# A change to a kernel

A Trainium2 kernel in Tile. Each change is traced through the code before it is run; then its result is given, and at the end why.

## The inputs

From the reference program:

~~~python
D_MODEL = 1024
BATCH = 1
SEQ = 1024
DEPTH = 2
N_META = 16
NORM_EPS = 1e-6
SSM_D_INNER = 2 * D_MODEL
SSM_HEAD_DIM = 64
SSM_HEADS = SSM_D_INNER // SSM_HEAD_DIM
SSM_GROUPS = 4
SSM_HEADS_PER_GROUP = SSM_HEADS // SSM_GROUPS
SSM_STATE = 128
SSM_CONV = 4
SSM_CHUNK = 256
SSM_CONV_DIM = SSM_D_INNER + 2 * SSM_GROUPS * SSM_STATE
SSM_IN_DIM = SSM_D_INNER + SSM_CONV_DIM + SSM_HEADS
SB_HEAD_DIM = 64
SB_HEADS = D_MODEL // SB_HEAD_DIM
SB_WIDTH = SB_HEADS * SB_HEAD_DIM
SB_Q_BLOCK = 128
D_FF = 256 * ((8 * D_MODEL // 3 + 255) // 256)
FFN_CONV = 3
kernel_name = 'hybrid_ssd_stickbreaking_yoco'
_drawn_inputs = setup_inputs
def setup_inputs(seed: int = 0) -> dict:
    key = jax.random.key(seed)
    ks = jax.random.split(key, 32)
    n_a = DEPTH // 2
    n_b = DEPTH - n_a
    f32 = jnp.float32
    def nrm(k, shape, scale):
        return jax.random.normal(k, shape, f32) * scale
    def gain(k, shape):
        return 1.0 + 0.02 * jax.random.normal(k, shape, f32)
    dt0 = jnp.exp(jax.random.uniform(ks[6], (n_a, SSM_HEADS), f32, np.log(1e-3), np.log(1e-1)))
    dt_bias = dt0 + jnp.log(-jnp.expm1(-dt0))
    return {
        'x': jax.random.normal(ks[0], (BATCH, SEQ, D_MODEL), f32),
        'meta_tokens': nrm(ks[1], (N_META, D_MODEL), 1.0),
        'ssd_norm': gain(ks[2], (n_a, D_MODEL)),
        'ssd_w_in': nrm(ks[3], (n_a, D_MODEL, SSM_IN_DIM), D_MODEL ** -0.5),
        'ssd_conv_w': nrm(ks[4], (n_a, SSM_CONV, SSM_CONV_DIM), SSM_CONV ** -0.5),
        'ssd_conv_b': nrm(ks[5], (n_a, SSM_CONV_DIM), 0.02),
        'ssd_dt_bias': dt_bias,
        'ssd_a_log': jnp.log(jax.random.uniform(ks[7], (n_a, SSM_HEADS), f32, 1.0, 16.0)),
        'ssd_d_skip': jax.random.uniform(ks[8], (n_a, SSM_HEADS), f32, 0.5, 1.5),
        'ssd_gate_norm': gain(ks[9], (n_a, SSM_D_INNER)),
        'ssd_w_out': nrm(ks[10], (n_a, SSM_D_INNER, D_MODEL), SSM_D_INNER ** -0.5),
        'kv_norm': gain(ks[11], (D_MODEL,)),
        'w_kv': nrm(ks[12], (D_MODEL, 2 * SB_WIDTH), D_MODEL ** -0.5),
        'sb_norm': gain(ks[13], (n_b, D_MODEL)),
        'sb_w_q': nrm(ks[14], (n_b, D_MODEL, SB_WIDTH), D_MODEL ** -0.5),
        'sb_w_o': nrm(ks[15], (n_b, SB_WIDTH, D_MODEL), SB_WIDTH ** -0.5),
        'ffn_norm': gain(ks[16], (DEPTH, D_MODEL)),
        'ffn_w_up': nrm(ks[17], (DEPTH, D_MODEL, 2 * D_FF), D_MODEL ** -0.5),
        'ffn_conv_w': nrm(ks[18], (DEPTH, FFN_CONV, 2 * D_FF), FFN_CONV ** -0.5),
        'ffn_conv_b': nrm(ks[19], (DEPTH, 2 * D_FF), 0.02),
        'ffn_w_down': nrm(ks[20], (DEPTH, D_FF, D_MODEL), D_FF ** -0.5),
        'final_norm': gain(ks[21], (D_MODEL,)),
    }
def setup_inputs(seed=0):
    import zlib
    import numpy as np
    out = dict(_drawn_inputs(seed))
    spreads = {}
    factors = {'ssd_gate_norm': 3.409,
     'kv_norm': 6.223,
     'sb_norm': 8.0,
     'ffn_norm': 3.678,
     'ffn_conv_b': 3.706,
     'final_norm': 2.754}
    for name, (base, spread) in spreads.items():
        noise = np.random.default_rng([zlib.crc32(name.encode()), seed]).standard_normal(out[name].shape)
        drawn = base * np.exp(spread * noise) if base else spread * noise
        out[name] = jnp.asarray(drawn.astype(out[name].dtype))
    for name, factor in factors.items():
        out[name] = (out[name] * factor).astype(out[name].dtype)
    return out
~~~

## The kernel

This version passes the check below. Parts that the changes do not touch are left out, as marked.

~~~python
from contextlib import ExitStack
from itertools import cycle, islice
import concourse.bass as bass
import concourse.tile as tile
from concourse import mybir
from concourse._compat import with_exitstack
F32 = mybir.dt.float32
F32R = mybir.dt.float32r
AF = mybir.ActivationFunctionType
ALU = mybir.AluOpType
P = 128
D = 1024
KD = D // P
META = 16
SEQ = 1024
L = META + SEQ
EPS = 1e-6
CB = 116
CH = [(c * CB, min(CB, L - c * CB)) for c in range(9)]
TT = [(0, 348), (348, 348), (696, 344)]
TW = 352
# ... lines 22 to 28 stand in the diff
    def __init__(self, at, lead):
        self.at, self.lead = at, lead
        self.n = L - at
        self.half, self.tile = self.n // 2, self.n // 4
        self.wide = [(t, self.tile) for t in (0, self.tile)] if self.half > 512 else [(0, self.half)]
    def span(self, j):
        a = self.lead if j == 0 else 0
        return self.tile * j - a, self.tile + a
    def part(self, x):
        a = self.lead if x == 0 else 0
        return self.half * x - a, self.half + a
FFN = Tokens(0, 0), Tokens(META, HB)
# ... lines 41 to 47 left out
PAIRS = 8
# ... lines 49 to 73 left out
def pieces(eng, out, x, y, op):
# ... lines 75 to 80 left out
    for a in range(0, n, step):
        c = slice(a, min(a + step, n))
        done.append(eng.tensor_tensor(out[:, c], x[:, c], y[:, c], op=op))
    return done
class Trunk:
    def __init__(self, ctx, tc, a):
        self.tc, self.nc, self.a = tc, tc.nc, a
        nc = self.nc
        self.cp = ctx.enter_context(tc.tile_pool(name="cp", bufs=1))
        self.qp = ctx.enter_context(tc.tile_pool(name="qp", bufs=NQ))
        self.tmps = ctx.enter_context(tc.tile_pool(name="up", bufs=8))
        self.wp = ctx.enter_context(tc.tile_pool(name="wp", bufs=3))
        self.mp = ctx.enter_context(tc.tile_pool(name="mp", bufs=2, space=bass.MemoryType.PSUM))
        self.sp = ctx.enter_context(tc.tile_pool(name="sp", bufs=SMB, space=bass.MemoryType.PSUM))
        self.dp = ctx.enter_context(tc.tile_pool(name="dp", bufs=1, space=bass.MemoryType.DRAM))
# ... lines 96 to 100 left out
    def nm(self, s):
        self.n += 1
        return f"{s}_{self.n}"
    def Q(self, s, dt=F32):
        return self.qp.tile([P, QW], dt, tag="Q", name=self.nm(s))
    def tmp(self, s):
        return self.tmps.tile([P, TW], F32, tag="U", name=self.nm(s))
    def mm(self, s="mm"):
        return self.mp.tile([P, 512], F32, tag="mm", name=self.nm(s))
    def sm(self, s="sm"):
        return self.sp.tile([P, 512], F32, tag="sm", name=self.nm(s))
    def lg(self, s="lg"):
        return self.lp.tile([P, 512], F32, tag="lg", name=self.nm(s), bufs=LGB)
    def lg2(self, s="lg"):
        return self.lp.tile([P, 2, 512], F32, tag="lg", name=self.nm(s), bufs=1)
    def two_banks(self):
        return self.tc.tile_pool(name="lp", bufs=1, space=bass.MemoryType.PSUM)
    def ex(self, s="ex"):
        return self.sp.tile([P, 512], F32, tag="ex", name=self.nm(s), bufs=1)
    def small(self, s):
        return self.cp.tile([P, 4], F32, tag=s, name=self.nm(s), bufs=4)
    def par(self, name, i=0, w=1):
        o, _ = _PAR[name]
        if name == "ssd_norm":
            return self.first[:, i : i + w]
        return self.params[:, o + i : o + i + w]
    def consts(self):
        nc, cp = self.nc, self.cp
        self.params = cp.tile([P, NPAR], F32, tag="params", name="params")
        self.first = cp.tile([P, KD], F32, tag="first", name="first")
        nc.gpsimd.dma_start(self.first, self.a["params"][:, :KD])
# ... lines 132 to 137 left out
        self.ones = cp.tile([P, P], F32, tag="ones", name="ones")
        nc.vector.memset(self.ones, 1.0)
        self.eps = cp.tile([P, 1], F32, tag="eps", name="eps")
        nc.vector.memset(self.eps, EPS)
        self.half_eps = cp.tile([P, 1], F32, tag="half_eps", name="half_eps")
        nc.vector.memset(self.half_eps, -0.5 * EPS)
# ... lines 144 to 151 left out
        w32 = self.wp.tile([P, 1024], F32, tag="w32", name=self.nm("w32"))
# ... lines 153 to 165 left out
    def mm3(self, out, wh, wl, uh, ul, first, last, joins=False, tie=None):
        mm = self.nc.tensor.matmul
        self.behind(mm(out, wh, uh, start=first, stop=False, skip_group_check=joins), tie, "behind the sums of squares")
        mm(out, wh, ul, start=False, stop=False, skip_group_check=joins)
# ... lines 170 to 190 left out
        ps = self.sm("ms")
# ... lines 192 to 196 left out
        nc.scalar.activation(y, y, AF.Exp, scale=-0.5)
# ... lines 198 to 236 left out
        rows = [h[k][:, s0 : s0 + n] for k in range(KD)]
# ... lines 238 to 248 left out
        ps = self.project(w, u, j, 0, bank=bank)
# ... lines 250 to 252 left out
    def parts(self, t, u, s0, n, g, eng=None):
        nc = self.nc
        h, l = (x[:, HALO + s0 : HALO + s0 + n] for x in u)
        if g is None:
            nc.scalar.activation(h, t, AF.Copy)
            eng.tensor_tensor(l, t, h.bitcast(F32), op=ALU.subtract)
        else:
            hi = nc.scalar.activation(h, t, AF.Copy, scale=g)
            return hi, nc.vector.scalar_tensor_tensor(l, t, g, h.bitcast(F32), op0=ALU.mult, op1=ALU.subtract)
    def project(self, w, u, j, halo, m=P, kb=KD, bank=None):
        s0, n = TT[j]
        ps = (bank or self.mm)("pj")
# ... lines 265 to 269 left out
    def conv(self, ps, out, n, taps, halo, wcol, bcol, between=lambda: None, tie=None):
        nc = self.nc
        o = halo - taps + 1
        nc.scalar.activation(out, ps[:, o : o + n], AF.Identity, scale=wcol(0), bias=bcol)
        between()
        for i in range(1, taps):
            ins = nc.vector.scalar_tensor_tensor(out, ps[:, o + i : o + i + n], wcol(i), out, op0=ALU.mult, op1=ALU.add)
            self.behind(ins, tie, "behind the forms")
    def load_x(self, pool, mx, first):
        nc, a = self.nc, self.a
        H = HEADS
# ... lines 281 to 285 left out
        xs = []
# ... lines 287 to 297 left out
        w32 = self.wp.tile([P, 1024], F32, tag="w32", name="w32_0")
        nc.sync.dma_start(w32, first)
        w0 = [self.wp.tile([P, 1024], F32R, tag=t, name=self.nm(t)) for t in ("wh", "wl")]
        wdt = self.wp.tile([P, 1024], F32, tag="w32", name="wdt")[:, : KD * H]
# ... lines 302 to 314 left out
        made = {}
# ... lines 316 to 328 left out
        def scale(c, parts, tie=None):
# ... lines 330 to 347 left out
        def tile(j):
            a, b, c = range(3 * j, 3 * j + 3)
            if j == 0:
                square(a, None)
                square(b, None)
            factors(j, 0, 2)
            if j == 0:
                square(c, self.last_exp)
            scale(a, [(nc.vector, 0, D)])
            factors(j, 2, 1)
            scale(b, [(nc.scalar if j else nc.vector, 0, D)], None if j else self.first_factor)
            if j == 0:
                self.behind(nc.scalar.activation(w0[0], w32, AF.Copy), self.last_exp, "behind the factors")
                pieces(nc.gpsimd, w0[1], w32, w0[0].bitcast(F32), ALU.subtract)
            scale(c, [(nc.vector, 0, D // 2), (nc.scalar, D // 2, D)])
            transposed(j, range(KD // 2))
            if j < 2:
                hi, lo = made[j, KD // 2 - 1]
                square(a + 3, hi)
                square(b + 3, lo)
            transposed(j, range(KD // 2, KD))
            if j < 2:
                square(c + 3, made[j, KD - 1][0])
# ... lines 371 to 415 left out
        for i, ps in enumerate(banks):
# ... lines 417 to 438 left out
        ps = (bank or (self.ex if f % 3 == 2 else self.mm))("acc")
# ... lines 440 to 449 left out
    def dt_path(self, ps, heads, cp):
        nc, a = self.nc, self.a
        H, C = HEADS, 9 * HEADS
        aneg = heads[:, 1]
        G = 3 * H
        rows = self.tmp("rows")
        nc.gpsimd.memset(rows[:G, TT[2][1] : 3 * CB], 0.0)
        for j, (_, n) in enumerate(TT):
# ... lines 458 to 466 left out
        bias = heads[:CB, 0].unsqueeze(1).to_broadcast([CB, 9, H])
# ... lines 468 to 470 left out
        nc.scalar.activation(e, e, AF.Exp, scale=-1.0)
# ... lines 472 to 480 left out
        last = self.cols[:CB, 0, 8]
# ... lines 482 to 508 left out
        def tile(w, j):
            s0, n = TT[j]
            ps = self.project(w, u, j, HALO, bank=self.ex if j == 2 else None)
            t = out[0][:, s0 : s0 + n]
            self.conv(ps, t, n, 4, HALO, lambda i: self.par("ssd_conv_w", cv * 4 + i), self.par("ssd_conv_b", cv), self.settle)
            self.open.append(lambda: self.behind(nc.scalar.activation(t, t, AF.Silu), self.silu_tie, "behind the factors"))
        return self.a["w_in"][col // P], tile
    def in_group(self, u, g, out):
        def block(col, cv):
            row = []
            src, tile = self.in_block(u, col, cv, row)
            def first(w, j):
                if j == 0:
                    row.append(self.Q("xbc"))
                    out.append(row[0])
                tile(w, j)
            return src, first
        return [block(DI + (4 * g + q) * P, 4 * g + q) for q in range(4)] + [
            block(2 * DI + g * P, 16 + g), block(2 * DI + (GROUPS + g) * P, 20 + g)]
    def gate_group(self, u, g, x, acc, later):
        nc = self.nc
        tt = nc.vector.tensor_tensor
        def block(q):
            def tile(w, j):
                s0, n = TT[j]
                ps = self.project(w, u, j, 0, bank=self.ex if j == 2 else None)
                z = self.tmp("z")
                nc.scalar.activation(z[:, :n], ps[:, :n], AF.Silu)
                self.settle()
                later(j, lambda: product(j, z))
            def product(j, z):
                s0, n = TT[j]
                xq = x[q][:, s0 : s0 + n]
                tt(xq, xq, z[:, :n], op=ALU.mult)
                self.open.append(lambda: square(j, z))
            def square(j, z):
                s0, n = TT[j]
                nc.scalar.activation(z[:, :n], x[q][:, s0 : s0 + n], AF.Square)
                if q == 0:
                    acc[j] = z
                elif q == 1:
                    nc.vector.scalar_tensor_tensor(acc[j][:, :n], acc[j][:, :n], EPS * (DI // GROUPS) / P, z[:, :n], op0=ALU.add, op1=ALU.add)
                else:
                    tt(acc[j][:, :n], acc[j][:, :n], z[:, :n], op=ALU.add)
            return self.a["w_in"][4 * g + q], tile
# ... lines 554 to 574 left out
        nc.scalar.activation(y, s, AF.Ln, scale=1.0 / width)
        nc.scalar.activation(y, y, AF.Exp, scale=-0.5)
# ... lines 577 to 614 left out
        dk = pool.tile([P, 1024], F32, tag="D", name=self.nm("D"))
# ... lines 616 to 676 left out
        py = self.sm("y")
# ... lines 678 to 692 left out
    def mixer(self, mx):
# ... lines 694 to 703 left out
        with self.tc.tile_pool(name="ssd", bufs=3) as pool:
# ... lines 705 to 708 left out
            def later(j, f):
                if 3 * j + 2 < len(done):
                    f()
                else:
                    waiting.append((j, f))
# ... lines 714 to 721 left out
            for n, _ in enumerate(group, 3):
                if n % 3 == 2:
                    next(dt, None)
                if n == 14:
                    w0 = self.load_w(blocks[0][0], D)
            work = self.stream(blocks, w0)
            E = mybir.EngineType
            with self.tc.manual_schedule(engines={E.PE, E.DVE, E.Activation, E.Pool}):
                ahead = self.ssd_decays(0, rows[0][5], 0, pool)
                dk, ce = next(ahead)
                for g in range(GROUPS):
# ... lines 733 to 735 left out
                    for c in range(9):
                        if g == c == 0:
                            next(work)
                            given = 1
                        for _ in ahead:
                            pass
                        begun = False
                        ops = self.ssd_front(g, x, bt, ct, c, dk, pool)
                        now = dk, ce
                        for _ in range(sum(share[: c + 1]) - given):
                            next(work)
                            if not begun:
# ... lines 748 to 750 left out
                                dk, ce = next(ahead)
                            else:
                                next(ahead, None)
                            given += 1
                        state = self.ssd_back(g, x, c, *now, *ops, state, pool)
                        if g == 3:
                            done.append(c)
# ... lines 758 to 763 left out
                next(work)
                r = [self.tmp("r0") for _ in TT]
                for t, (s0, n) in zip(r, TT):
                    self.nc.sync.dma_start(t[:, :n], self.gr_d[0:1, s0 : s0 + n].to_broadcast([P, n]))
                y0 = y0, [self.Q("yh", F32R) for _ in y0]
                for j in range(3):
                    self.split_y(0, *y0, j, r[j])
                    next(work, None)
                for _ in work:
                    pass
        return rows[3][:4], yd, list(zip(y0[1], y0[0]))
# ... lines 775 to 779 left out
    def split_y(self, g, y, hi, j, r):
        nc = self.nc
        s0, n = TT[j]
        for q in range(4):
            lo, h, t = y[q][:, s0 : s0 + n], hi[q][:, s0 : s0 + n], self.tmp("t")[:, :n]
            nc.vector.scalar_tensor_tensor(t, lo.bitcast(F32), self.par("gate_norm", 4 * g + q), r[:, :n], op0=ALU.mult, op1=ALU.mult)
            nc.scalar.activation(h, t, AF.Copy)
            nc.vector.tensor_tensor(lo, t, h.bitcast(F32), op=ALU.subtract)
    def out_proj(self, y3, yd, ops, pool):
# ... lines 789 to 791 left out
        rows = {}
        for g in range(3):
            if g:
# ... lines 795 to 800 left out
                ops = list(zip(hi, y))
            for f in range(KD):
# ... lines 803 to 808 left out
                for s0, n in TT:
                    self.accumulate(h, f, s0, n, lambda i, f: (w[0][:, i * P : i * P + P], w[1][:, i * P : i * P + P]), ops, HB, next(banks), new=g == 0)
                for k in ADDS.get((g, f), ()):
                    self.add_rows(h[k], rows.pop(k))
        half = lambda x: [self.split_half(y3[q][:, L // 2 * x : L // 2 * (x + 1)], "y") for q in range(4)]
        first = half(0)
        ws = [self.load_wd(a["w_out"][12 + i], i < 2) for i in range(4)]
        return self.enter_ffn(0, h, [(ws, lambda: first), (ws, lambda: half(1))], pool)
    def load_wd(self, src, row):
        return self.load_w(src, D, out=[self.Q("w", F32R) for _ in range(2)] if row else None)
    def enter_ffn(self, layer, h, last, pool):
        nc, g = self.nc, FFN[layer]
        FN, S = g.tile, g.half
        r = self.rp.tile([P, QW], F32, tag="r", name=self.nm("r"))
        if not g.lead:
            nc.gpsimd.tensor_copy(r[:, :HB], self.zero[:, :HB])
        d = self.dp.tile([KD, P, g.n], F32, tag=f"hm{layer}", name=f"hm{layer}")
        banks = cycle((self.mm, self.lg, self.ex, self.mm, self.lg))
        ms, made = {}, {}
        def operands(x):
            made[x] = last[x][0], last[x][1]()
        def tile(j, work):
            ws, ops = made[j // 2]
# ... lines 832 to 852 stand in the diff
        def form_tiles():
            out = {}
# ... lines 855 to 860 stand in the diff
                    nc.gpsimd.memset(x.bitcast(F32)[:, HB + 2 * FN : 2 * FW], 0.0)
                both = [tuple(x[:, k % 2 * 2 * FW : k % 2 * 2 * FW + HB + 2 * FN] for x in wide[k // 2]) for k in range(KD // 2)]
                out[1] = [tuple(x[:, : HB + FN] for x in hl) for hl in both]
                out[5] = [tuple(x[:, FN :] for x in hl) for hl in both]
                return both
            return out, own, wide
        def store(j, m=1):
            c, n = FN * j, FN * m
            for k in range(KD):
                nc.sync.dma_start(d[k, :, c : c + n], h[k][:, HB + c : HB + c + n])
        self.after_factors = None
# ... lines 872 to 879 stand in the diff
            yield
            nc.tensor.matmul(ms[0][:, : g.span(0)[1]], self.ones, sums, start=True, stop=True)
            factors(0)
            yield
            yield from islice(work, 3)
        tile(1, first(self.squares))
        factors(1)
        store(1)
        for j in (2, 3):
            tile(j, work)
            factors(j)
        self.after_factors, self.after_sums = self.last_factor, self.last_ms
        store(2, 2)
        for _ in work:
            pass
        return d, ws0, forms, rest()
# ... lines 896 to 911 stand in the diff
        K = range(KD // 2)
        out, own, wide = tiles
        s = slice(2 * FN * t, 2 * FN * t + N2)
        new = slice(s.start + HB * t, s.stop)
        b1, b2 = [h[k][:, s] for k in K], [h[k + KD // 2][:, s] for k in K]
        b11, b12, b21, b22 = [[b[:, c] for b in rows] for rows in (b1, b2) for c in (slice(0, N), slice(FN, N2))]
        def product(ks, part):
# ... lines 919 to 925 stand in the diff
                low = nc.vector.tensor_tensor(hl[1], x, hl[0].bitcast(F32), op=ALU.subtract)
                if t:
                    self.behind(hi, last[0], "behind the factors and the form in front")
# ... lines 929 to 956 stand in the diff
            product(range(KD // 2, KD), 0)
            yield
            both = wide()
            parts(*columns(both, b2, slice(0, N)))
            yield
            product(K, 1)
            yield
# ... lines 964 to 984 stand in the diff
        H = D // 2
        tt = lambda out, x, y, op: pieces(nc.gpsimd, out, x, y, op)
        g, v = (self.wp.tile([P, 1024], F32, tag="w32", name=self.nm("w32")) for _ in range(2))
        nc.sync.dma_start(g, a["w_up"][layer, b])
        nc.sync.dma_start(v, a["w_up"][layer, KF + b])
        x, y = (pool.tile([P, QW], F32, tag="x32", name=self.nm("x32"), bufs=2) for _ in range(2))
        def parts(t, n, own, place=None):
            p, tags = (pool, ("fh", "fl")) if own else (self.wp, ("wh", "wl"))
            hi, lo = place or [p.tile([P, 1024], F32R, tag=tag, name=self.nm(tag)) for tag in tags]
            high = nc.scalar.activation(hi[:, :n], t, AF.Copy)
            if b == 1 and not own and n == D:
                self.behind(high, self.after_factors, "behind the factors")
                for c in (slice(0, n // 2), slice(n // 2, n)):
                    self.first_low = nc.vector.tensor_tensor(lo[:, c], t[:, c], hi[:, c].bitcast(F32), op=ALU.subtract)
                    self.behind(self.first_low, self.last_low, "behind the forms")
            else:
                if b == 1:
                    self.behind(high, self.last_high, "behind the forms")
                tt(lo[:, :n], t, hi[:, :n].bitcast(F32), op=ALU.subtract)
            return hi, lo
        f1 = parts(g, D, False)
        yield
        tt(x[:, :H], v[:, :H], v[:, H:], op=ALU.add)
        tt(x[:, H:D], x[:, :H], g[:, :H], op=ALU.subtract)
        f2 = parts(x[:, :D], D, True)
        tt(y[:, :H], g[:, :H], v[:, :H], op=ALU.subtract)
        tt(y[:, H:D], g[:, H:], x[:, H:D], op=ALU.subtract)
        f3 = parts(y[:, :D], D, True)
        place = None
        if b == 0:
            f4 = self.wp.tile([P, 1024], F32R, tag="w32", name=self.nm("f4"))
            place = f4[:, :H], f4[:, H:]
        f4 = parts(v[:, H:], H, False, place)
        yield [(*f1, 0), (*f1, H), (*f2, H), (*f2, 0), (*f3, 0), (*f3, H), (*f4, 0)]
    def up(self, layer, w0, forms, rest, pool):
        nc = self.nc
        tt = nc.vector.tensor_tensor
        FN = FFN[layer].tile
# ... lines 1023 to 1029 stand in the diff
                    c = slice(c0 + k * P, c0 + k * P + P)
                    self.mm3(ps[:, :N], wh[:, c], wl[:, c], *forms[t][0][i][k], start and k == 0, k == KD // 2 - 1, not start, self.after_sums if late is not None and i and k == 0 else None)
                return ps
            def conv(x, i, c):
                o = self.tmp("c")
                self.conv(x, o[:, :FN], FN, 3, HB, lambda q: self.par(cw, (KF * i + b) * 3 + q), self.par(cb, KF * i + b), tie=None if late is None else self.first_low)
                if i == 0:
                    nc.scalar.activation(o[:, :FN], o[:, :FN], AF.Silu)
                return o
# ... lines 1039 to 1067 stand in the diff
            yield
            product(6, y, False)
            run(lambda: done(made["g0"], conv(y, 1, 0), 2 * t))
            yield
        turn = cycle((0, 0, 1))
        for b in range(KF):
# ... lines 1074 to 1088 stand in the diff
                for _ in t:
                    if late:
                        late.pop(0)()
        return d
    def down(self, layer, gd, hd, pool, after, each=None):
        nc, a = self.nc, self.a
        FN, S, H = FFN[layer].tile, FFN[layer].half, D // 2
        wide = FFN[layer].wide
        tt = nc.vector.tensor_tensor
        pt = lambda out, x, y, op: pieces(nc.gpsimd, out, x, y, op)
        ADD, SUB = ALU.add, ALU.subtract
        half = lambda j: slice(S - S * j, 2 * S - S * j)
# ... lines 1101 to 1105 left out
        def pair(t, w):
            return t[:, : 2 * w].rearrange("p (q c) -> p q c", q=2)
        class Set:
# ... lines 1109 to 1111 left out
            def load_g(me, i, j):
                me.b[i, j] = pair(self.Q("b"), QW // 2)[:, :, :S]
                nc.sync.dma_start(me.b[i, j], gd[NW * i + me.k : NW * i + me.k + 2, :, half(j)].rearrange("q p c -> p q c"))
            def load_w(me, j, i):
                p, tag = next(me.tags)
                t = p.tile([P, QW if tag == "x32" else 1024], F32, tag=tag, name=self.nm("w"))[:, :D]
                nc.sync.dma_start(t.rearrange("p (q c) -> p q c", q=2), a["w_down"][layer, NW * i + me.k : NW * i + me.k + 2, :, H * j : H * j + H].rearrange("q p c -> p q c"))
                me.w[j, i] = t
            def operands(me, i):
                b, w = me.b, me.w
                b11, b12, b21, b22 = b[0, 0], b[0, 1], b[1, 0], b[1, 1]
                a11, a12, a21, a22 = w[0, 0], w[0, 1], w[1, 0], w[1, 1]
                a = {7: (a21, a11, a21, SUB), 6: (a21, a22, a21, SUB), 5: (a11, a11, a21, ADD), 3: (a21, a12, a21, SUB)}.get(i)
                b = {7: (b12, b22, b12, SUB), 6: (b11, b11, b12, ADD), 5: (b12, b22, b11, SUB), 4: (b11, b21, b11, SUB)}.get(i)
                for x, n in ((a, 2), (b, 1)):
                    if x:
                        d = tt(*x[:3], op=x[3])
                        behind_low(d, n)
                        if x is b and i == 4 and 5 in adds:
                            behind(d, adds[5][(me.k % 4 + 1) * len(adds[5]) // 4 - 1], "behind the sums of the product in front")
                        if i == 7:
                            behind(d, self.last_up, "behind the up projection")
                x, y = {1: (b11, a11), 7: (b12, a21), 6: (b11, a21), 5: (b12, a11), 3: (b22, a21), 4: (b11, a22), 2: (b21, a12)}[i]
                gh, gl = (pair(self.Q(z, F32R), QW // 2)[:, :, :S] for z in ("gh", "gl"))
                wh, wl = (self.wp.tile([P, 1024], F32R, tag=z, name=self.nm(z)) for z in ("wh", "wl"))
                copied[:] = [nc.scalar.activation(wh, y, AF.Copy)]
                split[:] = pt(wl, y, wh.bitcast(F32), op=SUB)[-1:]
                self.last_copy = nc.scalar.activation(gh, x, AF.Copy)
                lows.append(tt(gl, x, gh.bitcast(F32), op=SUB))
                return gh, gl, wh, wl
        kinds = (self.mm, self.sm, self.lg, self.sm, self.mm, self.sm, self.lg, self.ex)
        def part(ps, op, f, t, first):
            gh, gl, wh, wl = op
            for q in range(2):
                s0, n = wide[t]
                c, e = slice(q * H + f * P, q * H + f * P + P), slice(s0, s0 + n)
                self.mm3(ps[:, :n], wh[:, c], wl[:, c], gh[:, q, e], gl[:, q, e], first and q == 0, not first and q == 1)
        ahead, token_lows = None, []
        def sums():
            for todo in SUMS:
                for f in range(4):
                    for x, y in todo:
                        total = tt(acc[x, f], acc[x, f], acc[y, f], op=ADD)
                        behind(total, self.last_add, "behind the products")
                        if ahead:
                            behind(total, ahead, "behind the plain rows' low parts")
# ... lines 1158 to 1176 left out
        def add(i, f, t, ps, first):
            s0, n = wide[t]
            x = acc[i, f][:, s0 : s0 + n]
            if first and i in (1, 5, 6, 7):
                nc.scalar.activation(x, ps[:, :n], AF.Copy)
            else:
                self.last_add = tt(x, x, ps[:, :n], op=ADD)
                if not first:
                    adds.setdefault(i, []).append(self.last_add)
        rows = range(2 * NW, KF)
        ws, us = [], {}
        def fetch(b):
            w32 = self.wp.tile([P, 1024], F32, tag="w32", name=self.nm("w32"))
            nc.sync.dma_start(w32, a["w_down"][layer, b])
            return w32
        def weights(w32, hi, lo):
            high = nc.scalar.activation(hi, w32, AF.Copy)
            behind(high, copied[-1], "behind the copies in front")
            low = pt(lo, w32, hi.bitcast(F32), op=SUB)
            behind(low[0], split[-1], "behind the low parts in front")
            copied.append(high)
            split.append(low[-1])
            ws.append((hi, lo))
        def tokens(x):
            us[x] = []
            for b in rows:
# ... lines 1203 to 1205 left out
                high = nc.scalar.activation(hi, lo.bitcast(F32), AF.Copy)
                low = tt(lo, lo.bitcast(F32), hi.bitcast(F32), op=SUB)
                token_lows.append(low)
# ... lines 1209 to 1215 left out
        own = lambda: (pool.tile([P, 1024], F32R, tag=z, name=self.nm(z)) for z in ("fh", "fl"))
        common = lambda: (self.wp.tile([P, 1024], F32R, tag=z, name=self.nm(z)) for z in ("wh", "wl"))
        plan = [(r, i, x) for r in range(len(rounds)) for i in PRODUCTS for x in range(2)]
        made = {}
# ... lines 1220 to 1226 left out
        for m in range(0, len(plan), 2):
            r, i, _ = plan[m]
            last = r + 1 == len(rounds)
# ... lines 1230 to 1287 left out
    def heads(self, u, p, pool):
        nc, a = self.nc, self.a
        class Pair:
# ... lines 1291 to 1293 left out
            def load(me, kind):
# ... lines 1295 to 1300 left out
                w32 = self.wp.tile([P, 1024], F32, tag="w32", name=self.nm("w32"))
# ... lines 1302 to 1304 left out
                def scale():
                    v = w32.rearrange("p (k c) -> p k c", k=KD)
                    pieces(nc.gpsimd, v, v, self.par(gain, 0, KD).unsqueeze(2).to_broadcast([P, KD, P]), ALU.mult)
                def parts():
                    me.w[kind] = wh, wl = [self.wp.tile([P, 1024], F32R, tag=t, name=self.nm(t)) for t in ("wh", "wl")]
                    nc.scalar.activation(wh, w32, AF.Copy)
                    pieces(nc.gpsimd, wl, w32, wh.bitcast(F32), ALU.subtract)
# ... lines 1312 to 1351 left out
            def stack(me, j, q):
# ... lines 1353 to 1359 left out
                for a, own in enumerate((slice(0, 64), slice(64, P))):
                    t, hi, lo = out[a]
                    nc.vector.tensor_tensor(lo[own], q[own, :n], hi[own].bitcast(F32), op=ALU.subtract)
                    both = t[:, : 2 * TW].bitcast(F32).rearrange("p (i c) -> p i c", i=2)[:, :, :n]
                    nc.sync.dma_start(both[64 - 64 * a : P - 64 * a], both[own])
                me.qd[j] = [x[1:] for x in out]
            def place(me):
# ... lines 1367 to 1380 left out
        for j, (s0, _) in enumerate(TT):
# ... lines 1382 to 1398 left out
        ps = self.lg2()
# ... lines 1400 to 1436 left out
    def values(self, p, visit, wt, v, o, od):
        nc = self.nc
        first, last = visit[0], visit[-1]
# ... lines 1440 to 1457 left out
    def attention(self, u, pool, hd):
        od = self.dp.tile([PAIRS, 2, P, L], F32, tag="o_d", name="o_d")
# ... lines 1460 to 1466 left out
        turns, ready, wts, os, late, chores = [], [], {}, {}, [], []
        behind = self.o_blocks(hd, od)
        self.unit_bank = self.mm
        def flush(n):
# ... lines 1471 to 1475 left out
            if len(turns) > n:
# ... lines 1477 to 1481 left out
                if jj == 0 and i == visit[-1]:
                    ready.append((p, visit))
        first = pairs[0]
        for kind in "kqv":
            for f in first.load(kind):
                f()
        for kind, j, bank in (("k", 0, self.mm), ("q", 0, self.mm), ("k", 1, self.sm), ("q", 1, self.ex)):
            for h in range(2):
                for f in first.half(kind, j, h, bank):
# ... lines 1491 to 1495 left out
        for p in range(PAIRS):
            prev = None
            for n, (i, jj) in enumerate(steps):
                if jj == i // 3:
                    prev = [None]
                now = {0: pairs[p], -1: pairs[p + 1]} if p + 1 < PAIRS else {0: pairs[p]}
                bt = self.weigh(i, jj, now[0].qd[i // 3], now[0].ks, prev, pool)
                todo, late = late, []
                now[0].place()
                if p == 0 and n < 2:
                    first.half("v", 0, n)
                if p + 1 == PAIRS:
                    if n in ends:
                        *what, parts = ends[n]
                        late += now[0].half(*what, parts=parts)
                    if n >= BEHIND:
                        next(behind)
                for own, pair in now.items():
                    if p + 1 < PAIRS and (own, n) in halves:
                        late += pair.half(*halves[own, n])
                for f in todo:
                    late += f() or []
# ... lines 1518 to 1520 left out
                for own, pair in now.items():
                    if (own, n) in loads:
                        chores += pair.load(loads[own, n])
                flush(LAG)
                turns.append((p, i, jj, bt))
        both = self.lg2("acc")
        banks = iter([lambda s, a=a: both[:, a] for a in range(2)])
        self.unit_bank = lambda s: next(banks, self.mm)(s)
        self.adds = []
        while turns or ready:
            next(behind)
            next(behind)
# ... lines 1533 to 1536 left out
        return od, behind
    def fetch_o(self, od, p, x):
        g = FFN[1]
        s0, m = g.part(x)
        t = self.Q("o", F32R)
        both = t.rearrange("p (y c) -> p y c", y=2)[:, :, :m]
        self.nc.sync.dma_start(both.bitcast(F32), od[p, :, :, g.at + s0 : g.at + s0 + m].rearrange("y p c -> p y c"))
        return both[:, 0], both[:, 1]
    def o_blocks(self, hd, od):
        nc, a, g = self.nc, self.a, FFN[1]
        at, n, K = g.at - g.lead, g.n + g.lead, PAIRS // 2
        self.ho = h = [None] * KD
        ws, rows = {}, [None, None]
        def fetch_w(f):
            ws[f] = self.wp.tile([P, 1024], F32, tag="w32", name=self.nm("w32"))
            nc.sync.dma_start(ws[f][:, : K * P], a["w_o_f"][f][:, : K * P])
        def parts(f):
            w32 = ws[f][:, : K * P]
            wh, wl = (self.wp.tile([P, 1024], F32R, tag=t, name=self.nm(t))[:, : K * P] for t in ("wh", "wl"))
            nc.scalar.activation(wh, w32, AF.Copy)
            pieces(nc.gpsimd, wl, w32, wh.bitcast(F32), ALU.subtract)
            ws[f] = wh, wl
# ... lines 1559 to 1561 left out
        def unit(f, j):
            w = ws[f]
            self.accumulate(h, f, *g.span(j), lambda i, f: tuple(x[:, i * P : i * P + P] for x in w), rows[j // 2], HB, self.unit_bank, g.part(j // 2)[0])
        rows[0] = [self.fetch_o(od, p, 0) for p in range(K)]
# ... lines 1566 to 1568 left out
        parts(0)
        yield
        parts(1)
# ... lines 1572 to 1576 left out
        rows[1] = [self.fetch_o(od, p, 1) for p in range(K)]
# ... lines 1578 to 1585 left out
        parts(2)
# ... lines 1587 to 1590 left out
        for x, (f, j) in enumerate(order):
            if x % 4 == 2 and x // 4 + 3 < KD:
                parts(x // 4 + 3)
                if x // 4 + 4 < KD:
                    fetch_w(x // 4 + 4)
                    fetch_h(x // 4 + 4)
            unit(f, j)
            yield
    def o_proj(self, od, blocks, pool):
        a = self.a
        first = PAIRS // 2
        self.unit_bank = self.mm
        for _ in blocks:
# ... lines 1604 to 1611 stand in the diff
            self.nc.sync.dma_start(self.gfin, self.a["final_norm"].to_broadcast([P, D]))
        for i in {0: (0, 1), 1: (2,)}.get(j, ()):
            self.finish_tokens(h, [(t, P) for t in range(FFN[1].tile * i, FFN[1].tile * (i + 1), P)])
    def finish_tokens(self, h, chunks):
        nc = self.nc
        s0, n = chunks[0][0], sum(m for _, m in chunks)
        ss = self.small("fs")
        accs = self.square_sum([h[k][:, s0 : s0 + n] for k in range(KD)], n, D)
        pss = self.sm("fs")
# ... lines 1621 to 1624 left out
        for i, (t0, m) in enumerate(chunks):
            y = self.Q("y")[:, :D]
            for b in range(2):
                w = slice(512 * b, 512 * b + 512)
# ... lines 1629 to 1631 left out
                if b:
                    nc.scalar.activation(y[:m, w], p[:m], AF.Copy, scale=r[:m, i : i + 1])
# ... lines 1634 to 1637 left out
    def finish_last(self):
        nc = self.nc
        FN = FFN[1].tile
        T0 = 3 * FN
        chunks = [(o, P) for o in range(0, FN, P)]
        ys, ps = [], []
        sums = []
        def block(h, f):
            t = h[f][:, T0 : T0 + FN]
            q = self.tmp("sq")
            nc.scalar.activation(q[:, :FN], t, AF.Square)
            if f in (0, KD - 1):
                sums.append(q)
            else:
                nc.vector.tensor_tensor(sums[0][:, :FN], sums[0][:, :FN], q[:, :FN], op=ALU.add)
            if f % 4 == 0:
                ps[:] = [self.sm("fin") for _ in chunks]
            if f == 0:
                ys.extend(self.Q("y")[:, :D] for _ in chunks)
            for p, (o, m) in zip(ps, chunks):
                nc.tensor.transpose(p[:m, f % 4 * P : f % 4 * P + P], t[:, o : o + m], self.ident)
            done = {3: (0, 4), 5: (4, 6)}.get(f)
            if done:
                a, e = (x * P for x in done)
                for p, y in zip(ps, ys):
                    nc.vector.tensor_tensor(y[:, a:e], p[:, a % 512 : a % 512 + e - a], self.gfin[:, a:e], op=ALU.mult)
        def each(h, f):
            if f:
                block(h, f - 1)
            if f < KD - 1:
                return
            block(h, f)
# ... lines 1670 to 1674 left out
            for i, (p, y, (o, m)) in enumerate(zip(ps, ys, chunks)):
                a, w, q = slice(0, 512), slice(512, 768), slice(768, 1024)
                nc.scalar.activation(y[:, a], y[:, a], AF.Copy, scale=r[:, i : i + 1])
# ... lines 1678 to 1681 left out
    def run(self, ctx):
# ... lines 1683 to 1685 left out
        with tc.tile_pool(name="mx", bufs=1) as mx:
            y3, yd, y0 = self.mixer(mx)
        self.rp = ctx.enter_context(tc.tile_pool(name="rp", bufs=1))
        with front, tc.tile_pool(name="ff0", bufs=2) as pool:
# ... lines 1690 to 1692 left out
            def to_attention(h, j, u):
                if j == 1:
                    self.first_key = self.load_w(self.a["w_kv"][0], D, self.par("kv_norm", 0, KD))
# ... lines 1696 to 1699 left out
        with self.two_banks() as self.lp, tc.tile_pool(name="att", bufs=2) as pool:
            E = mybir.EngineType
            with tc.manual_schedule(engines={E.PE, E.DVE, E.Activation, E.Pool}):
                od, blocks = self.attention(u, pool, h1)
        with self.two_banks() as self.lp, tc.tile_pool(name="ff1", bufs=2) as pool:
            d, *forms = self.o_proj(od, blocks, pool)
# ... lines 1706 to 1708 left out
def trunk_kernel(ctx: ExitStack, tc: tile.TileContext, a):
    Trunk(ctx, tc, a).run(ctx)
def _layout(i):
# ... lines 1712 to 1714 left out
    def conv(w):
        return np.ascontiguousarray(w.reshape(w.shape[0], -1, P).transpose(2, 1, 0)).reshape(P, -1)
# ... lines 1717 to 1722 left out
    params = np.concatenate([
        cols(i["ssd_norm"][0]), cols(i["ffn_norm"][0]), cols(i["ffn_norm"][1]), cols(i["kv_norm"]), cols(i["sb_norm"][0]),
        cols(i["ssd_gate_norm"][0]), cols(np.repeat(i["ssd_d_skip"][0], 64)), cols(i["ssd_conv_b"][0]), conv(i["ssd_conv_w"][0]),
        cols(i["ffn_conv_b"][0]), cols(i["ffn_conv_b"][1]), conv(i["ffn_conv_w"][0]), conv(i["ffn_conv_w"][1]),
# ... lines 1727 to 1757 left out
~~~

## The check

Each version is built for the chip and then run in the instruction-level simulator with its race detector on. The run must end, and the outputs must be finite and agree with the reference within bounds. A version can fail by a data race, a semaphore race, a deadlock, NaN or inf, wrong values, a read of memory that it has not written, or a refusal by the build. The simulator fills memory that was never written with NaN and refuses most reads of bytes that still belong to an earlier tile. Tile gives a tile its slot at its first write; tiles of one tag take their slots in the order in which the code first writes them, while other ready work may be reordered; a deadlock over slots is found when the kernel is built.

## Change 1, to the kernel above

~~~diff
--- before.py
+++ after.py
@@ -22,7 +22,7 @@
 QW = 1056
 HALO = 4
 NQ = 28
-NFT = 12
+NFT = 6
 HB = 2
 FW = 264
 class Tokens:
@@ -832,21 +832,20 @@
             ms[j] = self.sm("ms")
             for f in range(KD):
                 self.accumulate(h, f, *g.span(j), lambda i, f: (ws[i][0][:, f * P : f * P + P], ws[i][1][:, f * P : f * P + P]), ops, HB, next(banks), g.part(j // 2)[0])
-                self.square_row(ms[j], h, f, *g.span(j), KD if j == 0 else 1)
+                self.square_row(ms[j], h, f, *g.span(j), (KD, KD // 2, 1, 1)[j])
                 next(work, None)
         def factors(j):
             s0, n = g.span(j)
             c = r[:, HB + s0 : HB + s0 + n]
-            b, ps = self.tmp("y")[:, :n], ms.pop(j)[:, :n]
+            q, ps = self.tmp("yy")[:, :n], ms.pop(j)[:, :n]
             if j == 0:
                 self.ln_exp()
             nc.scalar.activation(c, ps, AF.Ln, scale=1.0 / D, bias=self.eps)
-            self.last_factor = nc.scalar.activation(c, c, AF.Exp, scale=-0.5)
-            nc.scalar.activation(b, ps, AF.Identity, scale=-0.5 / D, bias=self.half_eps)
-            q = self.tmp("yy")[:, :n]
-            nc.vector.tensor_tensor(q, c, c, op=ALU.mult)
-            nc.vector.tensor_tensor(b, b, q, op=ALU.mult)
-            nc.vector.scalar_tensor_tensor(c, b, 1.5, c, op0=ALU.add, op1=ALU.mult)
+            nc.scalar.activation(c, c, AF.Exp, scale=-0.5)
+            nc.scalar.activation(ps, ps, AF.Identity, scale=-0.5 / D, bias=self.half_eps)
+            self.last_factor = nc.scalar.activation(q, c, AF.Square)
+            nc.vector.tensor_tensor(ps, ps, q, op=ALU.mult)
+            nc.vector.scalar_tensor_tensor(c, ps, 1.5, c, op0=ALU.add, op1=ALU.mult)
         def rest():
             forms.append(form_tiles())
             yield from self.forms(layer, h, r, 1, forms[1], pool)
@@ -855,6 +854,7 @@
             def own(i):
                 hl = self.Q("bh", F32R), self.Q("bl", F32R)
                 out[i] = [tuple(x[:, k * FW : k * FW + HB + FN] for x in hl) for k in range(KD // 2)]
+                return hl
             def wide():
                 wide = [(self.Q("bh", F32R), self.Q("bl", F32R)) for _ in range(KD // 4)]
                 for x in wide[1]:
@@ -872,8 +872,8 @@
         ws0 = list(self.up_weights(layer, 0, pool))[-1]
         operands(0)
         tile(0, iter(()))
+        operands(1)
         store(0)
-        operands(1)
         forms = [form_tiles()]
         work = self.forms(layer, h, r, 0, forms[0], pool)
         def first(sums):
@@ -896,16 +896,16 @@
     def square_row(self, ms, h, f, s0, n, m):
         q = self.sm("sq")[:, :n] if m > 1 and f == 0 else self.tmp("sq")[:, :n]
         self.nc.scalar.activation(q, h[f][:, HB + s0 : HB + s0 + n], AF.Square)
-        if m > 1:
+        if 1 < m > f:
             if f:
                 out = q if f == m - 1 else self.squares
                 self.nc.vector.tensor_tensor(out, self.squares, q, op=ALU.add)
                 q = out
             self.squares = q
-        if m == 1:
-            self.last_ms = self.nc.tensor.matmul(ms[:, :n], self.ones, q, start=f == 0, stop=f == KD - 1, skip_group_check=True)
+        if m - 1 <= f and m < KD:
+            self.last_ms = self.nc.tensor.matmul(ms[:, :n], self.ones, q, start=f == m - 1, stop=f == KD - 1, skip_group_check=True)
     def ft(self, pool, s="ft"):
-        return pool.tile([P, FW], F32, tag="ft", name=self.nm(s), bufs=NFT)
+        return pool.tile([P, 2 * FW], F32, tag="ft", name=self.nm(s), bufs=NFT)
     def forms(self, layer, h, r, t, tiles, pool):
         nc, gain, FN = self.nc, f"ffn_norm{layer}", FFN[layer].tile
         N, N2 = HB + FN, HB + 2 * FN
@@ -919,7 +919,7 @@
             c = slice(new.start, s.start + N) if part == 0 else slice(s.start + N, new.stop)
             for k in ks:
                 nc.vector.scalar_tensor_tensor(h[k][:, c], h[k][:, c], self.par(gain, k), r[:, c], op0=ALU.mult, op1=ALU.mult)
-        last = [self.after_factors, None]
+        last = [None, None]
         def parts(hls, xs):
             for hl, x in zip(hls, xs):
                 hi = nc.scalar.activation(hl[0], x, AF.Copy)
@@ -929,28 +929,37 @@
                     self.behind(low, last[1], "behind the form in front")
                     last[:] = hi, low
             self.last_high, self.last_low = hi, low
-        def form(i, xs):
-            own(i)
-            parts(out[i], xs)
+        def two(x):
+            return x[:, : 2 * FW].rearrange("p (k c) -> p k c", c=FW)[:, :, :N]
+        def form(i, xs, joint=False):
+            hl = own(i)
+            if joint:
+                parts([tuple(two(x[:, 2 * FW * m :]) for x in hl) for m in range(2)], [two(x) for x in xs])
+            else:
+                parts(out[i], rows(xs) if i else xs)
+        def rows(xs):
+            return [x[:, FW * m : FW * m + N] for x in xs for m in range(2)]
         def columns(tiles, xs, c):
             return [tuple(x[:, c] for x in hl) for hl in tiles], [x[:, c] for x in xs]
         def minus(xs, ys, place=None):
-            place = place or [self.ft(pool)[:, :N] for _ in K]
-            for o, x, y in zip(place, xs, ys):
+            place = place or [self.ft(pool) for _ in range(KD // 4)]
+            for o, x, y in zip(rows(place), xs, ys):
                 nc.vector.tensor_tensor(o, x, y, op=ALU.subtract)
             return place
         product(K, 0)
         if t:
             product(range(KD // 2, KD), 0)
-            yield
+            form(0, b11)
+            last[0] = self.after_factors
+            yield
+            both = wide()
             product(K, 1)
             yield
+            parts(*columns(both, b2, slice(0, N)))
             t1 = minus(b12, b11)
             product(range(KD // 2, KD), 1)
             yield
-            t2 = minus(b22, t1)
-            form(0, b11)
-            both = wide()
+            t2 = minus(b22, rows(t1))
         else:
             yield
             form(0, b11)
@@ -964,21 +973,18 @@
             product(range(KD // 2, KD), 1)
             yield
             t1 = minus(b12, b11)
-            t2 = minus(b22, t1)
+            t2 = minus(b22, rows(t1))
         yield
-        form(2, t2)
+        form(2, t2, not t)
         yield
-        form(3, t1)
+        form(3, t1, not t)
         yield
-        if t:
-            parts(both, b2)
-        else:
-            parts(*columns(both, b2, slice(N, N2)))
+        parts(*columns(both, b2, slice(N, N2)))
         yield
         t3 = minus(b22, b12)
-        form(4, t3)
+        form(4, t3, True)
         yield
-        form(6, minus(b21, t2, t2))
+        form(6, minus(b21, rows(t2), t2), True)
         yield
     def up_weights(self, layer, b, pool):
         nc, a = self.nc, self.a
@@ -1023,7 +1029,7 @@
         N = HB + FN
         cw, cb = f"ffn_conv_w{layer}", f"ffn_conv_b{layer}"
         d = self.dp.tile([KF, P, FFN[layer].n], F32, tag=f"g{layer}", name=f"g{layer}")
-        def block(b, t, w, late=None):
+        def block(b, t, w, late=None, early=False):
             def product(i, ps, start=True):
                 wh, wl, c0 = w[i]
                 for k in range(KD // 2):
@@ -1039,29 +1045,42 @@
             def done(g, v, j):
                 self.last_up = tt(g[:, :FN], g[:, :FN], v[:, :FN], op=ALU.mult)
                 nc.sync.dma_start(d[b, :, FN * j : FN * j + FN], g[:, :FN])
-            def copy(ps):
-                s = self.ft(pool)
+            def copy(ps, s):
                 nc.scalar.activation(s[:, :N], ps[:, :N], AF.Copy)
                 return s
+            def second():
+                product(1, x, False)
+                run(lambda: made.update(g0=conv(x, 0, 0)))
             add = lambda o, x, y: tt(o[:, :N], x[:, :N], y[:, :N], op=ALU.add)
+            made = {}
+            run = (lambda f: f()) if late is None else late.append
+            pair = lambda: [f[:, i : i + N] for f in [self.ft(pool)] for i in (0, FW)]
+            s1, s2 = pair()
             x = product(0, self.mm("p"))
-            p1 = copy(x)
-            yield
+            p1 = copy(x, s1)
+            yield
+            if early:
+                second()
+                yield
             y = product(2, self.sm("p"))
             add(y, y, p1)
-            u2 = copy(y)
-            yield
+            u2 = copy(y, s2)
+            yield
+            s3, s4 = pair() if late is None else (self.tmp("p") for _ in range(2))
             z = product(3, (self.ex if next(turn) else self.lg)("p"))
-            p5 = copy(z)
+            p5 = copy(z, s3)
             add(z, z, u2)
             yield
-            made = {}
-            run = (lambda f: f()) if late is None else late.append
-            product(1, x, False)
-            run(lambda: made.update(g0=conv(x, 0, 0)))
-            yield
-            u3 = copy(product(4, y, False))
-            run(lambda: (add(p5, p5, u3), made.update(v1=conv(p5, 1, 1))))
+            if not early:
+                second()
+                yield
+            product(4, y, False)
+            if late is None:
+                add(x, p5, y)
+                v1 = x
+            else:
+                u3, v1 = copy(y, s4), p5
+            run(lambda: (late is not None and add(p5, p5, u3), made.update(v1=conv(v1, 1, 1))))
             yield
             product(5, z, False)
             run(lambda: done(conv(z, 0, 1), made["v1"], 2 * t + 1))
@@ -1074,15 +1093,19 @@
             made = second if b == 1 else self.up_weights(layer, b, pool)
             w = list(made)[-1] if b else w0
             late = [] if b == 0 else None
-            s, t = block(b, 0, w, late), block(b, 1, w)
+            s, t = block(b, 0, w, late), block(b, 1, w, early=b == 0)
             if b:
                 for _ in zip(s, t):
                     pass
             else:
                 next(rest)
-                for _ in s:
+                for _ in range(6):
+                    next(s)
                     next(rest, None)
                 for _ in rest:
+                    pass
+                next(t)
+                for _ in s:
                     pass
                 second = self.up_weights(layer, 1, pool)
                 next(second)
@@ -1604,8 +1627,8 @@
             pass
         ops = [self.fetch_o(od, p, 0) for p in range(first, PAIRS)]
         ws = [self.load_wd(a["w_o"][first + i], i < 2) for i in range(4)]
-        second = [self.fetch_o(od, p, 1) for p in range(first, PAIRS)]
-        return self.enter_ffn(1, self.ho, [(ws, lambda: ops), (ws, lambda: second)], pool)
+        second = lambda: [self.fetch_o(od, p, 1) for p in range(first, PAIRS)]
+        return self.enter_ffn(1, self.ho, [(ws, lambda: ops), (ws, second)], pool)
     def finish(self, h, j):
         if j == 0:
             self.gfin = self.wp.tile([P, D], F32, tag="w32", name="gfin")
~~~

### Trace

1. Hunks in order.
 - `NFT` goes 12 to 6.
 - `square_row` gets m = 8, 4, 1, 1 by j.
 - `factors` works in place in the `ms` PSUM bank; its last ACT instruction is a Square into `q` (tag U).
 - `own` returns its two Q tiles.
 - `operands(1)` moves ahead of `store(0)`.
 - `square_row` sums on DVE while `1 < m > f`, then uses matmuls.
 - `ft` becomes [P, 528].
 - `forms` gains paired tiles, `joint` instructions and a new order for t = 1.
 - `block` gets `early`, paired `ft` tiles, two U tiles when late, and reuses bank x for `v1`.
 - `up` runs six steps of s, drains `rest`, starts t, then finishes s.
 - `o_proj` fetches `second` lazily.

2. Space: `ft` held 12 × 264 × 4 = 12672 bytes per partition and now holds 6 × 528 × 4 = 12672. There is no growth.

3. Does `square_row` still sum all eight rows?
 - j = 0, m = 8: f = 0 writes a `sm` bank, f = 1..6 add into it, and f = 7 writes the U tile `q`. `m < KD` is false, so the matmul comes from `first(sums)`.
 - j = 1, m = 4: f = 0 takes a `sm` bank, f = 1 and 2 add, and f = 3 writes `q`. A matmul follows with `start=f == m - 1`, true at f = 3. Rows 4 to 7 are fresh squares with start false, stop at 7. All eight rows count once.
 - j = 2, 3: m - 1 = 0, so start is at f = 0.
 - `first(self.squares)` is evaluated before tile 1 rebinds that name, so ms[0] still gets tile 0's sum.
 - Each add has one PSUM input and one SBUF input, inside the limit of one PSUM tensor input the Trainium skill gives for VectorE (PSUM). Matmul operands are SBUF.

4. Can `sm` run out in tile 1? First writes are the squares bank at f = 0, ms[0] at f = 1 (the generator's first step only yields) and ms[1] at f = 3. The squares bank is last read by the add ahead of that matmul, and ms[0] ends with `factors(0)`. Even two slots would turn over, because each release depends only on earlier code.

5. `factors`: Ln reads `ps` before Identity overwrites it with -0.5(ms/D + eps). `q` is c squared after the Exp, the product lands in `ps`, and c becomes (ps + 1.5)·c. This is the former formula. `tensor_tensor(ps, ps, q)` has one PSUM input and a 4-byte PSUM output; the last instruction has `ps` and SBUF `c`. `ms.pop(j)` in `factors(0)` follows the matmul into `ms[0]`. `last_factor` is still an ACT instruction, like the activations tied behind it.

6. Paired shapes: N is 262 for layer 0 (tile 260) and 258 for layer 1 (tile 256), both at most 264. `two` of `x[:, 528 * m :]` gives [P, 2, N] at columns 528m and 528m + 264. `out[i][k]` starts at 264k, the same places. `rows(place)` orders tile 0 halves 0, 1, then tile 1, giving k = 0..3. Columns past N are neither written nor read. A rearranged, sliced view followed by `.bitcast(F32)` already occurs on `gh` in `down`.

7. t = 1 order: does anything read unnormalised columns?
 - `product(K, 0)` and the b2 half of part 0 cover up to s.start + N; the first two columns were normalised under t = 0. `form(0, b11)` then reads only those.
 - `product(K, 1)` precedes `minus(b12, b11)`.
 - `parts(*columns(both, b2, slice(0, N)))` reads part 0 only. Part 1 of b2 precedes `minus(b22, rows(t1))` and the `slice(N, N2)` split.
 - `both` is assigned before its first use, and the two slices cover all N2 columns of `out[1]` and `out[5]`.
 - `minus(b21, rows(t2), t2)` follows form 2, which reads t2, and updates in place at equal addresses.

8. Ties: `last = [None, None]` passes None to `behind`, as the default `tie=None` and the old `last[1]` already do. After form 0, `last[0] = self.after_factors` is an instruction emitted in `enter_ffn`, since `rest` first advances inside `up`. `first_low` exists once `next(second)` has run, before any late conv. Every edge points backwards in code order.

9. `ft` slots, six: each `forms` call writes t1, t2, t3, two tiles each, and form 6 reuses t2. In `up`, s takes one tile A at its first step, then rest writes t1 and t2 (five live), then t3. A is last read by `add(z, z, u2)`, which runs at once, not in a late closure. t1 ends at form 3 and the `minus` reading it, ahead of t3. A waits on nothing deferred. For b > 0, s and t need two each.

10. Tag U, eight slots: late s keeps s3 and s4 until the second `late.pop`. Meanwhile t's early conv holds one, s's g0 a second, then v1 and the conv of z: six at most, and s4 is gone by then. This closes.

11. Q slots: t = 0 and t = 1 forms each use 5 × 2 + 4 = 14, and 28 equals `NQ`, as before. Where h is placed is in omitted lines; the form count is unchanged. `second` is fetched later than before, and `tile(2)` is the first reader of `made[1]`; `tile(1)` uses `made[0]` through `j // 2`.

12. Generators: normal steps end after products 0, 2, 3, 1, 4, 5, 6, so seven yields; early gives 0, 1, 2, 3, 4, 5, 6, also seven. Six `next(s)` calls are safe, and `rest` is drained before `next(t)` reads t = 1 forms. After that, t has six yields left and `late` four entries, so all are popped before b = 1.

13. Banks for b = 0: s keeps one `mm`, one `sm` and one `lg`; t takes the other `mm`, another `sm`, then its own z. x_t is opened before s's product 6, which writes y and asks for no new bank. No third `mm` is requested until t's convs end.

14. Bank x as `v1`: is x overwritten before g0 is formed? `second` emits `conv(x, 0, 0)` before `add(x, p5, y)` in both orders, and Tile tracks that WAR. The add has p5 in SBUF and y in PSUM, which is legal. It reads y after product 4 and before product 6, as the copy u3 did; p5 was copied before `add(z, z, u2)`. The late path instead copies y to s4 at once, so product 6 does not spoil it. Early product 1 accumulates on x after p1 was copied, so y still gets M2 + M0. Products 4 to 6 keep start false on bits that product 2 or 3 set.

15. Weighing: no fault was found. The riskiest new access is the DVE write into bank x; `run(lambda: made.update(g0=conv(x, 0, 0)))` emitted beforehand closes it. Slot pressure with omitted lines is the remaining doubt. The forecast is that the version passes.

Verdict before the run: it passes the check (chance of passing: 86 in 100).

### Result

The version passed the check.

## Why change 1 passed

A near version deadlocked:

~~~text
DeadlockException: Deadlock detected!
Tile w32_1216_9672 (needed by I-9674, InstDMACopy from kernel.py::994) is waiting for a slot of tag 'w32' of pool 'wp' (bufs=3); all of that tag's slots are held by f4_1051_8351, w32_1175_9275, w32_1176_9276.
Tile p_1199_9439 (needed by I-9440, InstMatmult from kernel.py::168) is waiting for a slot of tag 'mm' of pool 'mp' (bufs=2); all of that tag's slots are held by p_1151_9082, p_1174_9249.
Tile ft_1168_9227 (needed by I-9230, InstTensorTensor from kernel.py::947) is waiting for a slot of tag 'ft' of pool 'ff0' (bufs=6); all of that tag's slots are held by ft_1157_9129, ft_1158_9130, ft_1159_9139, ft_1161_9155, ft_1162_9156, ft_1167_9226.
[cut]
~~~

From that version to this one:

~~~diff
--- before.py
+++ after.py
@@ -1047,5 +1047,5 @@
                 nc.sync.dma_start(d[b, :, FN * j : FN * j + FN], g[:, :FN])
             def copy(ps, s):
-                nc.scalar.activation(s, ps[:, :N], AF.Copy)
+                nc.scalar.activation(s[:, :N], ps[:, :N], AF.Copy)
                 return s
             def second():
@@ -1067,5 +1067,5 @@
             u2 = copy(y, s2)
             yield
-            s3, s4 = pair()
+            s3, s4 = pair() if late is None else (self.tmp("p") for _ in range(2))
             z = product(3, (self.ex if next(turn) else self.lg)("p"))
             p5 = copy(z, s3)
~~~

The tightest place is tag `ft`: `NFT = 6`. The forms of t = 1 take two tiles each for t1, t2 and t3. In the near version block s took a seventh, by `s3, s4 = pair()`.

The message shows the six slots held by two tiles (1157, 1158), then 1159, then 1161, 1162, and 1167. Counting the names that `nm` hands out from `p_1151`, block s's `x` in the `mm` line, these are t1, the s3/s4 pair, t2 and the first tile of t3. The second tile of t3, 1168, waits.

The pair cannot leave in time. Its half s3 is `p5`, read by the late `conv(v1, 1, 1)`. The later taps of that conv are tied to `self.first_low`, which is tied to `self.last_low`, set by the last form, after t3. So the pair's slot waits on t3, which waits for a slot: a cycle, as long as no other slot is freed.

This version takes s3 and s4 from `self.tmp("p")` when `late` is set, so from block s only the first pair, s1/s2, uses `ft` beside the six form tiles. That pair ends at `add(z, z, u2)`, which is not deferred.

The rule is that a tile waits for a free slot of its tag; the message states it here. Why t1 had not yet been freed is not printed. The cut part may say. The `w32` and `mm` waits likely follow from the same stall. No program existed to reach a chip.

The trace in hindsight. Step 9 decided the slot question; its conclusion holds for this version, but one of its reasons does not carry it. "t1 ends at form 3 and the `minus` reading it, ahead of t3" treats code order as release: in the near run both t1 tiles still held slots when t3's first tile had one. So t1, t2 and t3 can need 2 + 2 + 2 = 6 slots, leaving no spare. Step 9 also passed over why s3 and s4 must stay out of `ft`; step 10 placed them in U without that reason.

The pass settles step 15's doubt about slot pressure for this build. Steps 4 and 11 rested partly on left-out lines: the number of `sm` slots and the place of h. Step 14's reuse of bank x agrees with the run.

To carry over. When pool slots are recut and a reader is deferred behind ties, count the deferred tile as live until the tied instruction, and do not free another tile merely because its last reader comes earlier in the code.
